# A change to a kernel

A Trainium2 kernel in raw Bass. Each change is traced through the code before it is run; then its result is given, and at the end why.

## The inputs

From the reference program:

~~~python
D_MODEL = 1024
BATCH = 1
SEQ = 256
DEPTH = 1
CTX_LEN = 256
GRID_W = 64
POOL_WINDOWS = (2, 4, 8, 16)
POOL_GROUPS = len(POOL_WINDOWS)
POOL_GROUP_DIM = 128
POOL_WIDTH = POOL_GROUPS * POOL_GROUP_DIM
GLA_HEADS = 4
GLA_DK = D_MODEL // 2
GLA_DV = D_MODEL
GLA_HK = GLA_DK // GLA_HEADS
GLA_HV = GLA_DV // GLA_HEADS
GLA_GATE_RANK = 16
GLA_GATE_NORMALIZER = 16.0
GLA_CHUNK = 64
N_BRANCHES = 2
IN_WIDTHS = (POOL_WIDTH, GLA_DK, GLA_DK, GLA_DV, GLA_DV, N_BRANCHES * D_MODEL, 2 * GLA_GATE_RANK)
IN_SPLITS = tuple(int(s) for s in np.cumsum(IN_WIDTHS)[:-1])
D_IN = int(sum(IN_WIDTHS))
N_GROUPS = 4
EXPERTS_PER_GROUP = 8
N_EXPERTS = N_GROUPS * EXPERTS_PER_GROUP
TOP_K_IN_GROUP = 2
D_EXPERT = D_MODEL // 2
MOD_CHUNKS = 6
EPS = 1e-6
DEPTH_2 = 2
HEAD_DIM = 64
N_MIXERS = 2
MOBA_HEADS = 16
MOBA_BLOCK = 256
MOBA_TOPK = 3
MOBA_Q_CHUNK = 32
DIL_GROUPS = ((128, 1), (512, 4), (2048, 16))
DIL_HEADS_PER_GROUP = 4
DIL_HEADS = DIL_HEADS_PER_GROUP * len(DIL_GROUPS)
def setup_inputs(seed=0):
    out = dict(first_inputs(seed))
    for name, value in second_inputs(seed + 1).items():
        if name != "x":
            out[name + "_2"] = value
    return out
def setup_inputs(seed=0):
    import zlib
    import numpy as np
    out = dict(_drawn_inputs(seed))
    spreads = {}
    factors = {'c_ctx': 3.33,
     'norm1_g': 3.456,
     'gla_a2_f': 3.613,
     'gla_a2_b': 3.747,
     'gla_onorm_g': 6.762,
     'pool_scale': 3.187,
     'router_grp_b': 64.0,
     'router_exp_b': 64.0,
     'norm2_g': 8.0}
    for name, (base, spread) in spreads.items():
        noise = np.random.default_rng([zlib.crc32(name.encode()), seed]).standard_normal(out[name].shape)
        drawn = base * np.exp(spread * noise) if base else spread * noise
        out[name] = jnp.asarray(drawn.astype(out[name].dtype))
    for name, factor in factors.items():
        out[name] = (out[name] * factor).astype(out[name].dtype)
    return out
~~~

## The kernel

This version passes the check below. Parts that the changes do not touch are left out, as marked.

~~~python
import numpy as np
import concourse.bass as bass
from concourse import mybir
from contextlib import ExitStack
P = 128
D = 1024
KT = D // P
T = 256
TT = T // P
CH = 64
NCH = T // CH
NH = 4
HV = 256
DK = NH * P
RANK = 16
POOLG = 4
WINDOWS = (2, 4, 8, 16)
NE, NG, EG = 32, 4, 8
DE = 512
FF = 4096
SLAB = 4096
# ... lines 22 to 28 left out
SLOTS = 32
CAP = SLOTS
SC_W = 384
def constants():
# ... lines 33 to 35 left out
    parts = {
# ... lines 37 to 41 left out
        "suf": (s > t) * inv, "pre": (s < t) * inv, "all": np.full((P, P), inv),
    }
    for g, w in enumerate(WINDOWS):
# ... lines 45 to 47 left out
        parts[f"pool{g}"] = inside / (hi - lo) - (s == t)
    freq = (1.0 / (10000.0 ** (np.arange(0, HD, 2, dtype=np.float32) / HD))).astype(np.float32)
    ang = np.arange(T, dtype=np.float32)[:, None] * freq[None, :]
# ... lines 51 to 57 stand in the diff
    at, cols, n = {}, [], 0
    for name, a in parts.items():
        a = np.asarray(a, np.float32)
        at[name] = (n, a.shape[1])
# ... lines 62 to 73 left out
CONST_AT, _ = constants()
# ... lines 75 to 85 left out
    kind, g = PRODUCTS[l][i]
    return (f"qkv{l}",) + divmod("qkv".index(kind) * GROUPS[l] + g, 2)
EXPERTS_PER_TURN = 4
# ... lines 89 to 96 stand in the diff
              ("w_in", 1): 3, ("w_in", 4): 0, ("mod", 5): 2, ("mod", 6): 3, ("mod", 7): 2, ("w_in", 0): 1, ("mod", 8): 3,
              ("mod", 9): 2, ("w_in", 5): 0, ("mod", 10): 3, ("mod", 11): 2, ("w_in", 6): 3, ("w_in", 7): 2, ("w_in", 8): 1,
              ("w_in", 9): 0, ("w_in", 10): 3, ("pool_br", 0): 2, ("gla_br", 0): 1, ("gla_br", 1): 0, ("w_o", 0): 3, ("w_o", 1): 2}
def slab_plan():
# ... lines 101 to 105 left out
    order += [("moe", s) for s in range(3 * NE)]
# ... lines 107 to 113 left out
def bank_plan():
# ... lines 115 to 142 left out
    for tt in range(TT):
        order += [("hT", 2 * tt, "A"), ("hT", 2 * tt + 1, "A"), ("router", tt, "A")]
    order += [("logits", 0, "V")]
    order += [("rank", 0, "V"), ("count", 0, "V")]
    order += [("moe", (turn, kind, j), o) for turn in range(TURNS) for kind, j, o in TURN]
    order += [("xT", (0, i), "V") for i in range(4)]
    for l in range(2):
        order += [("xT", (2 * l + 1, i), "V") for i in range(4)]
        order += [(f"ff{l}", i, "A") for i in range(FF // 256)]
        if l == 0:
            order += [("xT", (2, i), "V") for i in range(4)]
    return order
SLAB_AT = slab_plan()
_ORDER = bank_plan()
# ... lines 157 to 163 stand in the diff
    if _name == "moe":
        _slot = AHEAD_SLOTS[_s] if _s < AHEAD else MOE_SLOTS[(_s - AHEAD) % len(MOE_SLOTS)]
    elif _n < SLAB_AT["moe", 0]:
        _slot = MIXER_SLOT[_name, _s]
    else:
        _slot = RING - 1 - (_n - SLAB_AT["qkv0", 0]) % RING
# ... lines 170 to 198 left out
BANK_AT = {(name, i): n for n, (name, i, _) in enumerate(_ORDER)}
OWNER = [o for _, _, o in _ORDER]
def build(nc, a, out):
# ... lines 202 to 208 left out
    with ctx:
        def sem(name):
            return ctx.enter_context(nc.semaphore(name))
        def sb(name, shape):
            return ctx.enter_context(nc.sbuf_tensor(name, shape, F32))
        NC = sum(w for _, w in CONST_AT.values())
        const = sb("const", [P, NC])
        def C(name):
            o, w = CONST_AT[name]
            return const[:, o:o + w]
        ident, ones = C("ident"), C("ones")
# ... lines 220 to 236 stand in the diff
        sq = at(20 * K1, KT, T)
        squares = [at(o * K1, D) for o in (20, 21, 24, 25)]
        cT = at(22 * K1, KT, T)
# ... lines 240 to 247 left out
        xtok = at(28 * K1, TT, D)
        ctok = at(30 * K1, TT, D)
# ... lines 250 to 261 left out
        bc_g1, bc_sh2, bc_n2 = (at(o * K1, D) for o in (16, 17, 26))
        bc_gain2, bc_g2 = (at(ARENA - o * K1, D) for o in (1, 2))
        xres = at(22 * K1, TT, D)
        lgT = at(44 * K1 + 512, T)
        eq, key, one, two, next_ = (at(44 * K1 + 768 + TT * NE * i, TT, NG, EG) for i in range(5))
        m1, m2, km, geq, gkey, grp, gdiff, gexp, drop, w1_, w2_ = (at(45 * K1 + 128 + TT * NG * i, TT, NG) for i in range(11))
        gm, gkm, gsum = (at(45 * K1 + 256 + TT * i, TT) for i in range(3))
        tmp = at(28 * K1, TT, D)
        h2tok = at(30 * K1, TT, D)
        ttok = at(20 * K1, TT, D)
        o_ = 28 * K1
        pick = at(o_, TT, EXPERTS_PER_TURN * SLOTS)
# ... lines 274 to 284 stand in the diff
        dcol = at(44 * K1, TT, P)
        dcomb = at(44 * K1 + 256, T)
        def split_at(name, o, *dims):
            t = nc.alloc_sbuf_tensor_at(name, [P, int(np.prod(dims))], F32R, offset=arena_at + 4 * o)
            names = " ".join(f"x{i}" for i in range(len(dims)))
            return t[:, :].rearrange(f"p ({names}) -> p {names}", **{f"x{i}": d for i, d in enumerate(dims)})
        xhi = split_at("xhi", 18 * K1, KT, T)
        xlo = split_at("xlo", 16 * K1, KT, T)
        whi = split_at("whi", 24 * K1, WB, SLAB // 2)
        wlo = split_at("wlo", 28 * K1, WB, SLAB // 2)
        w3hi = split_at("w3hi", 36 * K1, SLAB // 2)
        w3lo = split_at("w3lo", 34 * K1, SLAB // 2)
        hres = at(20 * K1, TT, D)
        rsum_ = at(22 * K1, TT, D)
        fin_g = at(ARENA - K1, D)
# ... lines 300 to 361 left out
        OPENED = 2
        ring = ctx.enter_context(nc.psum_tensor("ring", [P, RB, 512], F32))
        acc = ctx.enter_context(nc.psum_tensor("acc", [P, TT, D], F32))
        consts_in = sem("consts_in")
        lr_in = sem("gate_rank_weights_in")
        pool_in = sem("pool_weights_in")
        router_in = sem("router_weights_in")
        ident_in = sem("identity_in")
        rows_in = sem("rows_in")
        tokens_in = {"x": sem("x_in"), "ctx": sem("ctx_in")}
        masks_in = sem("masks_in")
        landed = [sem(f"slab_landed{i}") for i in range(AHEAD)]
        used = sem("slab_used")
        bank_full = sem("bank_full")
        freed = {"V": sem("bank_freed_by_vector"), "A": sem("bank_freed_by_scalar")}
        bc_in = sem("broadcast_rows_in")
        bc2_in = sem("later_broadcast_rows_in")
        fin_in = sem("final_gain_in")
        x_again = sem("x_in_again")
        ln_in = [sem("mix_norm_rows_in"), sem("mlp_norm_rows_in")]
# ... lines 382 to 388 stand in the diff
        d_full = sem("dense_bank_full")
        d_act = sem("dense_scalar_done")
# ... lines 391 to 397 stand in the diff
        def freed_by(g):
            return freed[OWNER[g]], sum(o == OWNER[g] for o in OWNER[:g + 1])
        def moved(eng, name, i):
            eng.wait_ge(*freed_by(BANK_AT[name, i]))
        m0 = BANK_AT["moe", (0, "x", 0)]
        def mod_slot(s):
            return mod_row[:, MODS.index(s) % 2 if s in MODS else s % 2, :]
        def z_bank(t, tt):
            return bank_of("z", t) if tt == 0 else acc[:, t // 2, 512 * (t % 2):512 * (t % 2) + 512]
        def turn_bank(kind, j):
            return ring[:, (m0 + TURN_AT[kind, j]) % RB, :]
        def turn_full(it, kind, j):
            return it * len(TURN) + (m0 + TURN_AT[kind, j] + 1)
        def turn_moved(eng, it, kind, j, back=0):
            g = TURN_AT[kind, j]
            o = TURN[g][2]
            per = sum(x[2] == o for x in TURN)
            before = sum(x == o for x in OWNER[:m0]) - back * per + sum(x[2] == o for x in TURN[:g + 1])
            eng.wait_ge(freed[o], it * per + before)
# ... lines 417 to 428 left out
        def half_of(h):
            name, s, u = HALVES[h]
            src = slab_source(name, s)
# ... lines 432 to 460 left out
        def rotated_by(l, i):
            return G["rope_read"], sum(kind != "v" for kind, _ in (PRODUCTS[0] * l + PRODUCTS[l][:i + 1]))
        def product_read(eng, l, i):
            kind, g = PRODUCTS[l][i]
            if kind == "v":
                eng.wait_ge(G["value_ready"], groups_before(l, g) + 1)
            else:
                eng.wait_ge(*rotated_by(l, i))
        def product_bank(i):
            return acc[:, 0, 512 * (i % 2):512 * (i % 2) + 512]
        def output_bank(l):
            return ring[:, 0, :] if l == 0 else acc[:, 1, 0:512]
        def cross_bank(l, g):
            return ring[:, 1 if l == 0 else 1 + g, :]
        def slab_freed(n):
            name, s = SLABS[n]
# ... lines 477 to 483 stand in the diff
                bank_use = {0: ("u", 1), 1: ("qT", 1), 2: ("kc", 1), 3: ("v", 3), 4: ("v", 7)}[s]
            else:
                bank_use = ("mod_rows", s) if name == "mod" else ("ypool", 3)
            return bank_full, BANK_AT[bank_use] + 1
# ... lines 488 to 509 left out
        def view(n, k, w):
            return slot[SLOT_OF[n]][:, 0:k * w].rearrange("p (k n) -> p k n", k=k)
        block = ctx.enter_context(nc.Block())
        @block.sync
        def _(sp):
            def load(n, src):
                if BEFORE[n] is not None:
                    sp.wait_ge(*slab_freed(BEFORE[n]))
                sp.dma_start(view(n, src.shape[1], src.shape[2]), src).then_inc(landed[SLOT_OF[n]], 16)
            def expert_source(j, e):
# ... lines 520 to 526 stand in the diff
                if SLOT_OF[n] in PARTS:
                    for i, part in enumerate(parted):
                        sp.dma_start(part, src[:, SLAB // 2 * i:SLAB // 2 * (i + 1)]).then_inc(landed[SLOT_OF[n]], 16)
                else:
                    sp.dma_start(slot[SLOT_OF[n]], src).then_inc(landed[SLOT_OF[n]], 16)
            sp.dma_start(const[:, 0:P + 2], a["consts"][:, 0:P + 2]).then_inc(ident_in, 16)
            for dst, name in ((ctok, "ctx"), (xtok, "x")):
                sp.dma_start(dst, a[name][0].rearrange("(a p) n -> p a n", p=P)).then_inc(tokens_in[name], 16)
            moe0, per, ring_ = SLAB_AT["moe", 0], 12, len(MOE_SLOTS)
            looped = AHEAD + ring_
            def spread(dst, row, landing):
                sp.dma_start(dst, row.unsqueeze(0).to_broadcast([P, D])).then_inc(landing, 16)
            for (name, s), n in SLAB_AT.items():
# ... lines 540 to 547 left out
                if (name, s) == ("mod", 4):
                    sp.wait_ge(G["h_ready"], KT)
# ... lines 550 to 553 left out
                if (name, s) == ("w_in", 0):
# ... lines 555 to 557 left out
                    sp.dma_start(rb[NG:NG + NE, :], a["router_exp_b"].rearrange("o n -> n o")).then_inc(router_in, 16)
                if (name, s) == ("gla_br", 1):
                    sp.wait_ge(bank_full, BANK_AT["gate", 7] + 1)
                    sp.dma_start(xres, a["x"][0].rearrange("(a p) n -> p a n", p=P)).then_inc(x_again, 16)
                if (name, s) == ("w_in", 8):
                    sp.wait_ge(bank_full, BANK_AT["y1", 1] + 1)
# ... lines 564 to 566 left out
                if n == SLAB_AT["qkv0", 0] + RING:
                    sp.wait_ge(G["flag_ready"], 1)
                    with sp.If(sp.value_load(flag[0:1, 0:1]) > 0):
                        with sp.Fori(0, NE) as e:
                            sp.wait_ge(d_used, e + 1)
                            for j in range(3):
                                src = expert_source(j, e)
# ... lines 574 to 607 left out
        def _(act):
# ... lines 609 to 618 left out
            for name, n in VEC_ROWS:
                o = COL[name][0]
                src = a[name]
                while len(src.shape) > 1:
                    src = src[0]
# ... lines 624 to 670 left out
            for j in (2, 3):
                p_ = slice(32 * j, 32 * j + RANK)
# ... lines 673 to 686 left out
            def value_tokens(i):
                s, j = divmod(i, 4)
                dst = (vx, vc)[j // 2]
# ... lines 690 to 754 left out
            def token_std(n, tt, src, dst, eps, bias=0.0):
                act.activation(dst, src, ACT.Square, bias=bias, accum_out=lss[:, tt:tt + 1]).then_inc(G["ssq_ready"], 1)
                act.wait_ge(G["ssq_ready"], TT * n + tt + 1)
                act.activation(lstd[:, tt:tt + 1], lss[:, tt:tt + 1], ACT.Sqrt, bias=oeps[:, eps:eps + 1], scale=1.0 / D).then_inc(G["lstd_ready"], 1)
# ... lines 759 to 761 left out
            def residual_square(tt, q, n):
                f = slice(512 * q, 512 * q + 512)
                act.wait_ge(G["x1_ready"], n)
                if n > 2:
                    act.wait_ge(G["ssq_half"], n - 2)
                act.activation(at(44 * K1 + 512 * tt, 512), xres[:, tt, f], ACT.Square, accum_out=lsum[:, tt, q:q + 1]).then_inc(G["ssq_half"], 1)
            def residual_std(tt):
                act.wait_ge(G["ssq_half"], tt + 3)
                act.activation(lss[:, tt:tt + 1], lsum[:, tt, 0:1], ACT.Identity, bias=lsum[:, tt, 1:2]).then_inc(G["ssq_ready"], 1)
                act.wait_ge(G["ssq_ready"], tt + 1)
                act.activation(lstd[:, tt:tt + 1], lss[:, tt:tt + 1], ACT.Sqrt, bias=oeps[:, 0:1], scale=1.0 / D).then_inc(G["lstd_ready"], 1)
            def h_turned(i):
                tt, q = divmod(i, 2)
                b = take("hT", i).rearrange("p (k t) -> p k t", k=4)
                act.activation(hT[:, 4 * q:4 * q + 4, tt * P:(tt + 1) * P], b, ACT.Copy).then_inc(freed["A"], 1)
            def logits_out(tt):
                b = take("router", tt)[0:NG + NE, 0:P]
                act.activation(lgT[0:NG + NE, tt * P:(tt + 1) * P], b, ACT.Identity, bias=rb[:, 0:1]).then_inc(freed["A"], 1)
            def token_rows(tt):
                dst = ttok[:, tt, :].rearrange("p (k r) -> p r k", k=KT)
                act.activation(dst, h2tok[:, tt, :].rearrange("p (r k) -> p r k", k=KT), ACT.Copy).then_inc(G["ttok_ready"], 1)
# ... lines 783 to 795 left out
            token_rows(0)
            token_rows(1)
            act.wait_ge(G["lg_diff"], 1)
# ... lines 799 to 814 stand in the diff
                    act.wait_ge(d_full, e * 5 + 1)
                    act.activation(dcomb, d_bank(0)[:, 0:T], ACT.Copy).then_inc(d_act, 1)
                    for i in range(2):
                        act.wait_ge(d_full, e * 5 + (2 + 2 * i))
                        act.activation(dsilu[:, 2 * i:2 * i + 2, :], d_bank(1 + 2 * i).rearrange("p (k t) -> p k t", k=2), ACT.Silu).then_inc(d_act, 1)
            def x_high(n, i):
                tt, q = divmod(i, 2)
                b = take("xT", (n, i)).rearrange("p (k t) -> p k t", k=4)
                act.activation(xhi[:, 4 * q:4 * q + 4, tt * P:(tt + 1) * P], b, ACT.Copy).then_inc(G["xhi_ready"], 1)
            def layer_std(n, tt):
                act.wait_ge(G["centred_sum"], TT * (n - 1) + tt + 1)
# ... lines 826 to 832 stand in the diff
                x_high(0, i)
            split_hi(MIXER_HALVES + 1)
            for l in range(2):
# ... lines 836 to 839 left out
                def value(g):
                    i = PRODUCTS[l].index(("v", g))
                    act.wait_ge(*finished(h0 + i))
                    if g >= 2 or l:
                        act.wait_ge(G["weighted_done"], groups_before(l, g - 2) + 1)
                    b = product_bank(i).rearrange("p (a n) -> p a n", a=TT)
                    act.activation(vt[:, g % 2, :, :], b, ACT.Copy).then_inc(G["value_ready"], 1)
                def exps(g, j):
                    h = GROUP * g + j
                    act.wait_ge(G["max_ready"], heads_before(l, g) + j + 1)
                    act.activation(sc[:, j, 0:P], sc[:, j, 0:P], ACT.Exp, bias=nmax[:, 0, h:h + 1], accum_out=ssum[:, 0, h:h + 1])
                    act.activation(sc[:, j, P:SC_W], sc[:, j, P:SC_W], ACT.Exp, bias=nmax[:, 1, h:h + 1],
                                   accum_out=ssum[:, 1, h:h + 1]).then_inc(G["exp_ready"], 1)
                def turned_out(g, j):
                    act.wait_ge(G["turned_done"], heads_before(l, g) + j + 1)
                    before = g - 1 if l == 0 else g - 2
                    if before >= 0 or l:
                        act.wait_ge(G["weighted_done"], groups_before(l, max(before, -1)) + 1)
                    act.activation(pT[g % 2 if l else 0][:, j, :], ring[:, j, 0:SC_W], ACT.Copy).then_inc(G["pT_ready"], 1)
# ... lines 859 to 867 left out
                def unscaled(g):
                    act.wait_ge(G["weighted_done"], groups_before(l, g) + 1)
                    act.activation(att[:, g, :, :], output_bank(l).rearrange("p (a n) -> p a n", a=TT), ACT.Copy).then_inc(G["att_ready"], 1)
                def high(g):
                    act.wait_ge(G["crossed_done"], groups_before(l, g) + 1)
# ... lines 873 to 945 left out
        def _(dve):
# ... lines 947 to 961 left out
                    dve.tensor_tensor(in_half(lo, 1), of_half(raw, 1), in_half(hi.bitcast(F32), 1), ALU.subtract).then_inc(G["split_ready"], 1)
                else:
                    dve.tensor_tensor(lo, raw, hi.bitcast(F32), ALU.subtract).then_inc(G["split_ready"], 1)
# ... lines 965 to 974 left out
            dve.tensor_copy(cols[:, :], b[:, 0:NVEC]).then_inc(freed["V"], 1)
# ... lines 976 to 981 left out
            def mod_bc(s):
                b = take("mod_bc", s)
                dst = (bc_g1, bc_sh2, bc_gain2, bc_g2)[s // 2 - 2][:, 512 * (s % 2):512 * (s % 2) + 512]
                if s == 4:
                    dve.wait_ge(bc_in, 16 * 4)
                dve.tensor_tensor(dst, b, dst, ALU.add).then_inc(freed["V"], 1)
# ... lines 988 to 992 left out
                    dve.tensor_scalar(src[:, tt, :], src[:, tt, :], nstd[:, TT * n + tt:TT * n + tt + 1], None, ALU.mult).then_inc(G["tn_ready"], 1)
# ... lines 994 to 996 left out
                dve.tensor_copy(xT[:, 4 * q:4 * q + 4, tt * P:(tt + 1) * P], b).then_inc(freed["V"], 1)
# ... lines 998 to 1008 left out
                    dve.tensor_scalar(hT[:, kt, :], xT[:, kt, :], scale1[:, 0, kt:kt + 1], mod[:, kt, 0:1], ALU.mult, ALU.add).then_inc(G["h_ready"], 1)
            b = take("lr", 0)
            for j in range(2):
                p_ = slice(32 * j, 32 * j + RANK)
# ... lines 1013 to 1019 left out
                    dve.tensor_scalar(L[:, 2 * j + tt, :], z_bank(j, tt), 0.0, None, ALU.min).then_inc(freed["V"] if tt == 0 else v_step, 1)
# ... lines 1021 to 1030 left out
                    dve.tensor_tensor(v, v, ez[half][:, 2 * (st % 2):2 * (st % 2) + 2, :], ALU.subtract).then_inc(G["L_ready"], 1)
# ... lines 1032 to 1071 left out
                dve.tensor_tensor(dst, src, f.unsqueeze(3).to_broadcast([P, NH, f.shape[2], CH]), ALU.mult).then_inc(G["keys_ready"], 1)
# ... lines 1073 to 1079 left out
                dve.tensor_copy(full_[:, :, end, :], queries[:, :, end, :]).then_inc(G["keys_ready"], 1)
# ... lines 1081 to 1087 left out
            dve.tensor_tensor(hlo, hT, hhi.bitcast(F32), ALU.subtract).then_inc(G["hlo_ready"], 1)
# ... lines 1089 to 1097 left out
                    dve.tensor_copy(cross[:, h % 2, d, far], b[:, d, far]).then_inc(freed["V"], 1)
                dve.wait_ge(v_step, n_step[0])
                for k in range(2):
                    dve.tensor_tensor(cross[:, h % 2, k, P * k:P * k + P], diagonal[:, 0, k, :], diagonal[:, 1, k, :], ALU.add).then_inc(G["cross_ready"], 1)
# ... lines 1102 to 1109 left out
                dve.tensor_tensor(v, v, orstd[:, tt, :].unsqueeze(2).to_broadcast([P, NH, HV]), ALU.mult).then_inc(G["on_ready"], 1)
# ... lines 1111 to 1135 left out
                    dve.tensor_tensor(glo, gT, ghi.bitcast(F32), ALU.subtract).then_inc(G["glo_ready"], 1)
# ... lines 1137 to 1147 left out
                dve.tensor_tensor(zlo[:, v, :], sq[:, v, :], zhi[:, v, :].bitcast(F32), ALU.subtract).then_inc(G["zlo_ready"], 1)
# ... lines 1149 to 1156 left out
                dve.tensor_tensor(z, z, v, ALU.add).then_inc(G["z_ready"], 1)
# ... lines 1158 to 1171 left out
            half = [slice(512 * q, 512 * q + 512) for q in range(2)]
# ... lines 1173 to 1177 left out
                dve.tensor_tensor(xres[:, tt, f], tmp[:, tt, f], xres[:, tt, f], ALU.add).then_inc(G["x1_ready"], 1)
# ... lines 1179 to 1184 left out
                    dve.scalar_tensor_tensor(h2tok[:, tt, f], tmp[:, tt, f], lrstd[:, tt:tt + 1], bc_sh2[:, f], ALU.mult, ALU.add).then_inc(G["ht_ready"], 1)
# ... lines 1186 to 1210 left out
            dve.tensor_tensor(gdiff, lgg, of_tiles(gm), ALU.subtract).then_inc(G["lg_diff"], 1)
# ... lines 1212 to 1218 left out
            dve.scalar_tensor_tensor(next_, one, -3.0e38, lge, ALU.mult, ALU.add).then_inc(freed["V"], 1)
# ... lines 1220 to 1227 left out
            dve.tensor_tensor(chosen[:, :, :].rearrange(by_group, g=NG), eq, of_groups(grp), ALU.mult).then_inc(G["chosen_ready"], 1)
            dve.tensor_tensor(m2, m2, m1, ALU.subtract).then_inc(G["lg_diff"], 1)
            slot_row = C("slot")
            def picked(it):
                slots = slot_row[:, 0:SLOTS].unsqueeze(1).unsqueeze(1).to_broadcast([P, TT, EXPERTS_PER_TURN, SLOTS])
                at_ = pos[:, :, bass.ds(it * EXPERTS_PER_TURN, EXPERTS_PER_TURN)].unsqueeze(3).to_broadcast([P, TT, EXPERTS_PER_TURN, SLOTS])
                dve.tensor_tensor(pick.rearrange("p a (j s) -> p a j s", s=SLOTS), slots, at_, ALU.is_equal).then_inc(G["pick_ready"], 1)
            def weighed(it):
                for j in range(EXPERTS_PER_TURN):
                    for tt in range(TT):
                        e_ = bass.ds(it * EXPERTS_PER_TURN + j, 1)
                        dve.tensor_scalar(put[:, j, tt, :], slot_row, pos[:, tt, e_], comb[:, tt, e_], ALU.is_equal,
                                          ALU.mult).then_inc(G["put_ready"], 1)
            rank = take("rank", 0)[:, 0:TT * NE].rearrange("p (a e) -> p a e", a=TT)
            dve.wait_ge(G["chosen_ready"], 1)
            dve.tensor_tensor(pos[:, :, 0:NE], rank, chosen[:, :, :], ALU.mult).then_inc(freed["V"], 1)
            moved(dve, "rank", 0)
            picked(0)
            dve.wait_ge(G["rexp_ready"], 2)
# ... lines 1247 to 1253 left out
            dve.tensor_tensor(comb[:, :, 0:NE].rearrange(by_group, g=NG), one, of_groups(grp), ALU.mult).then_inc(G["comb_ready"], 1)
            dve.wait_ge(G["comb_ready"], 1)
            weighed(0)
            step(dve.scalar_tensor_tensor(over[:, :, :], pos[:, :, 0:NE], float(CAP), comb[:, :, 0:NE], ALU.is_gt, ALU.mult))
            dve.tensor_reduce(n_over[:, 0:1], take("count", 0)[:, 0:NE], AX.X, ALU.max).then_inc(freed["V"], 1)
            moved(dve, "count", 0)
# ... lines 1260 to 1288 stand in the diff
                    dve.tensor_copy(dcol, over[:, :, bass.ds(e, 1)].to_broadcast([P, TT, P])).then_inc(G["dcol_ready"], 1)
                    dve.wait_ge(d_landed, e * 48 + 48)
                    w2 = dslab[2].rearrange("p (k n) -> p k n", k=4)
                    dve.tensor_tensor(w2, w2, bc_g2.unsqueeze(1).to_broadcast([P, 4, D]), ALU.mult).then_inc(d_vec, 1)
                    for i in range(2):
                        dve.wait_ge(d_act, e * 3 + (2 + i))
                        v = dsilu[:, 2 * i:2 * i + 2, :]
                        dve.tensor_tensor(v, v, dcomb.unsqueeze(1).to_broadcast([P, 2, T]), ALU.mult).then_inc(G["dsilu_scaled"], 1)
                        dve.wait_ge(G["dsilu_scaled"], e * 2 + (i + 1))
                        dve.wait_ge(d_full, e * 5 + (3 + 2 * i))
# ... lines 1299 to 1306 stand in the diff
                b = bank_of("xT", (n, i)).rearrange("p (k t) -> p k t", k=4)
                dve.wait_ge(G["xhi_ready"], 4 * n + i + 1)
                v = xhi[:, 4 * q:4 * q + 4, tt * P:(tt + 1) * P].bitcast(F32)
                dve.tensor_tensor(xlo[:, 4 * q:4 * q + 4, tt * P:(tt + 1) * P], b, v, ALU.subtract).then_inc(freed["V"], 1)
            dve.wait_ge(fin_in, 16)
            for tt in range(TT):
                rstd(1, tt)
                for f in half:
                    dve.scalar_tensor_tensor(hres[:, tt, f], acc[:, tt, f], lrstd[:, tt:tt + 1], fin_g[:, f], ALU.mult, ALU.mult).then_inc(G["ht_ready"], 1)
# ... lines 1316 to 1319 left out
            def layer_norm(n, rows_, landing):
                def residual(tt):
# ... lines 1322 to 1331 left out
                    dve.tensor_scalar(nmean[:, tt:tt + 1], lsum[:, tt, 0:1], lsum[:, tt, 1:2], -1.0 / D, ALU.add,
                                      ALU.mult).then_inc(G["centred_sum"], 1)
                def scaled(tt):
                    dve.wait_ge(G["centred_sum"], TT * (n - 1) + tt + 1)
                    for f in half:
                        step(dve.scalar_tensor_tensor(hres[:, tt, f], rsum_[:, tt, f], nmean[:, tt:tt + 1], rows_[:, 0, f], ALU.add, ALU.mult))
                def shifted(tt):
                    rstd(n + 1, tt)
                    for f in half:
                        dve.scalar_tensor_tensor(hres[:, tt, f], hres[:, tt, f], lrstd[:, tt:tt + 1], rows_[:, 1, f], ALU.mult,
                                                 ALU.add).then_inc(G["ht_ready"], 1)
# ... lines 1343 to 1352 left out
            for l in range(2):
                h0 = HALF_AT[f"qkv{l}", 0, 0]
                ct, st = (C(n).unsqueeze(1).to_broadcast([P, 2, T]) for n in ("cos", "sin"))
                def rotary(i):
# ... lines 1357 to 1363 left out
                    dst = rot[:, "qk".index(kind), :, :]
                    scale = HD ** -0.5 if kind == "q" else 1.0
                    dve.scalar_tensor_tensor(by_cos, b, scale, ct, ALU.mult, ALU.mult)
                    dve.scalar_tensor_tensor(by_sin, b, scale, st, ALU.mult, ALU.mult).then_inc(G["rope_read"], 1)
                    dve.wait_ge(*rotated_by(l, i))
                    dve.tensor_tensor(dst[:, 0, :], by_cos[:, 0, :], by_sin[:, 1, :], ALU.subtract)
                    dve.tensor_tensor(dst[:, 1, :], by_cos[:, 1, :], by_sin[:, 0, :], ALU.add).then_inc(G["rot_ready"], 1)
                def masked(g, j):
# ... lines 1372 to 1375 left out
                    dve.tensor_tensor(sc[:, j, :], ring[:, j, 0:SC_W], masks[:, g if l else 0, :], ALU.add).then_inc(G["masked"], 1)
# ... lines 1377 to 1380 left out
                    dve.tensor_reduce(nmax[:, 1, h:h + 1], sc[:, j, P:SC_W], AX.X, ALU.max, negate=True).then_inc(G["max_ready"], 1)
# ... lines 1382 to 1391 left out
                    dve.tensor_tensor(by_head(att[:, g % 3, :, :]), src, f, ALU.mult).then_inc(G["scaled_ready"], 1)
# ... lines 1393 to 1404 left out
                    dve.tensor_tensor(attlo[:, v, :], b, atthi[:, v, :].bitcast(F32), ALU.subtract).then_inc(G["attlo_ready"], 1)
# ... lines 1406 to 1452 left out
                    dve.tensor_tensor(grouped(f12), over_groups(least[:, :, :]), grouped(n12), ALU.subtract).then_inc(G["share_diff"], 1)
# ... lines 1454 to 1480 left out
                    dve.tensor_tensor(v, v, v, ALU.mult).then_inc(G["hid_ready"], 1)
# ... lines 1482 to 1486 left out
                    dve.tensor_copy(hi, v3).then_inc(G["hid_ready"], 1)
                    dve.wait_ge(G["hid_ready"], 3 * c + 2)
                    dve.tensor_tensor(hidlo[:, i % HB, :, :], v3, hi.bitcast(F32), ALU.subtract).then_inc(G["hid_ready"], 1)
# ... lines 1490 to 1498 left out
        def _(pe):
# ... lines 1500 to 1508 left out
            def full(ins):
                ins.then_inc(bank_full, 1)
            def done(ins):
                ins.then_inc(used, 1)
            def turn(name, i, src, tt, q):
# ... lines 1514 to 1543 left out
            def first_half(b, h, n):
                _, wh, wl = half_of(h)
                pe.wait_ge(G["whi_ready"], h + 1)
                for w, x in ((wh, xhi), (wh, xlo), (wl, xhi)):
                    if w is wl:
                        pe.wait_ge(G["split_ready"], h + 1)
                    for kt in range(KT):
# ... lines 1551 to 1554 left out
                        for j in range(2):
                            ins = pe.matmul(b[:, j * T:(j + 1) * T], w[:, kt, j * P:(j + 1) * P], x[:, kt, :],
                                            start=(w is wh and x is xhi and kt == 0 and j == 0), stop=(w is wl and kt == KT - 1),
                                            skip_group_check=True)
# ... lines 1559 to 1583 left out
            def mod_bc(s):
# ... lines 1585 to 1644 left out
            for tt in range(TT):
                for j in range(4):
                    p_ = slice(32 * j, 32 * j + RANK + 1)
# ... lines 1648 to 1706 left out
            def crossings(h):
                for d in range(2):
                    b = bank("sT", (h, d))
                    for n in range(NCH):
                        q_ = dec[:, 0, d, h, n * CH:(n + 1) * CH]
                        j = n if d == 0 else NCH - 1 - n
                        first = j * (j - 1) // 2 - (0 if d == 0 else n + 1)
# ... lines 1714 to 1782 left out
            def z_ready(kt):
# ... lines 1784 to 1795 left out
            def turned_tile(i):
                pe.wait_ge(G["ht_ready"], i + 1)
# ... lines 1798 to 1806 left out
            pe.wait_ge(G["x1_ready"], 3)
# ... lines 1808 to 1822 left out
            pe.wait_ge(G["x1_ready"], 4)
            opened(1)
            pe.wait_ge(G["chosen_ready"], 1)
            b = bank("rank", 0)
            pe.matmul(b[:, 0:NE], C("upto"), chosen[:, 0, :], start=True, stop=True)
            pe.matmul(b[:, NE:2 * NE], C("upto"), chosen[:, 1, :], start=True, stop=False)
            full(pe.matmul(b[:, NE:2 * NE], ones, chosen[:, 0, :], start=False, stop=True))
            b = bank("count", 0)
            pe.matmul(b[:, 0:NE], ones, chosen[:, 0, :], start=True, stop=False)
            full(pe.matmul(b[:, 0:NE], ones, chosen[:, 1, :], start=False, stop=True))
            s0 = SLAB_AT["moe", 0]
            pe.wait_ge(G["ttok_ready"], 2)
            def experts(it, first):
                def t_bank(kind, j):
                    g = TURN_AT[kind, j] - RB
# ... lines 1838 to 1844 stand in the diff
                        pe.wait_ge(landed[at_slot], 16 * NTH[n] * PARTS.get(at_slot, 1))
# ... lines 1846 to 1854 stand in the diff
                    for kt in range(4):
                        for tt in range(TT):
                            f = (4 * q + kt) * P
# ... lines 1858 to 1873 stand in the diff
                            b = t_bank("w", q)
                            for i in range(2):
                                for tt in range(TT):
# ... lines 1877 to 1911 stand in the diff
                    pe.wait_ge(d_landed, e * 48 + 48)
                    pe.wait_ge(G["dcol_ready"], e + 1)
                    w1, w3 = (dslab[j].rearrange("p (k n) -> p k n", k=KT) for j in range(2))
# ... lines 1915 to 1931 left out
            for l in range(2):
                h0 = HALF_AT[f"qkv{l}", 0, 0]
                def project(i, kt):
                    kind, g = PRODUCTS[l][i]
                    if i == 0:
                        if kt == 0:
                            first_half(product_bank(0), h0, 2 * l).then_inc(G["projected"], 1)
# ... lines 1939 to 1943 left out
                    for j in range(2):
                        o, first, last = b[:, j * T:(j + 1) * T], kt == 0 and j == 0, kt == KT - 1
# ... lines 1946 to 1955 left out
                def scores(g):
# ... lines 1957 to 1962 left out
                    for tt, keys in ((0, P), (1, T)):
                        o = slice(P * tt, P * tt + keys)
                        for half in range(2):
                            for j in range(GROUP):
                                p_ = slice(32 * j, 32 * j + 32)
# ... lines 1968 to 1976 left out
                def weighted(g, j):
# ... lines 1978 to 1982 left out
                    b, p_ = output_bank(l), pT[g % 2 if l else 0][:, j, :]
# ... lines 1984 to 2114 left out
~~~

## The check

Each version is built for the chip and then run in the instruction-level simulator with its race detector on. The run must end, and the outputs must be finite and agree with the reference within bounds. A version can fail by a data race, a semaphore race, a deadlock, NaN or inf, wrong values, a read of memory that it has not written, or a refusal by the build. The simulator fills memory that was never written with NaN and refuses most reads of bytes that still belong to an earlier tile.

## Change 1, to the kernel above

~~~diff
--- before.py
+++ after.py
@@ -51,7 +51,6 @@
     parts["cos"] = np.tile(np.cos(ang).astype(np.float32).T, (4, 1))
     parts["sin"] = np.tile(np.sin(ang).astype(np.float32).T, (4, 1))
     parts["slot"] = np.broadcast_to(t % SLOTS + 1, (P, P))
-    parts["fold"] = (s % SLOTS) == (t % SLOTS)
     parts["selb"] = np.broadcast_to((s[:, :1] % 32 == 0) * 1.0, (P, P))
     parts["desc4"] = np.broadcast_to(np.arange(4, 0, -1.0), (P, 4))
     parts["desc8"] = np.broadcast_to(np.arange(8, 0, -1.0), (P, 8))
@@ -89,8 +88,7 @@
 TURNS = NE // EXPERTS_PER_TURN
 TURN = [("x", 0, "A"), ("x", 1, "V")]
 for _j in range(EXPERTS_PER_TURN):
-    TURN += [("up1", _j, "A"), ("up3", _j, "V")] + [("w", 0, "A"), ("w", 1, "V")] * (_j == 0)
-    TURN += [("t1", _j, "A"), ("t3", _j, "V"), ("down0", _j, "V"), ("down1", _j, "V")]
+    TURN += [("up", _j, "V")] + [("w", 0, "A"), ("w", 1, "V")] * (_j == 0) + [("down", _j, "V")]
 TURN_AT = {(kind, j): n for n, (kind, j, _) in enumerate(TURN)}
 MODS = (0, 2, 1, 3)
 MIXER_SLOT = {("mod", 0): 0, ("mod", 2): 1, ("mod", 1): 2, ("mod", 3): 3, ("w_in", 2): 0, ("w_in", 3): 1, ("mod", 4): 2,
@@ -157,7 +155,8 @@
 SLABS = list(SLAB_AT)
 RING, AHEAD = 4, 9
 MOE_SLOTS = (6, 1, 0, 3, 2, 7)
-AHEAD_SLOTS = MOE_SLOTS + (4, 5, 8)
+AHEAD_SLOTS = MOE_SLOTS + (5, 4, 8)
+EXPERT_SLABS = ("moe_w3", "moe_w1", "moe_w2")
 PARTS = {8: 2}
 SLOT_OF, NTH, BEFORE, _held = [], [], [], {}
 for _n, (_name, _s) in enumerate(SLABS):
@@ -220,17 +219,19 @@
         K1 = 1024
         ARENA = 45 * K1 + 9 * SC_W
         arena_at = -(-nc.sbuf_base // 32) * 32
-        slots_mem = sb("slots", [P, 16 * K1])
-        arena = sb("arena", [P, ARENA - 16 * K1])
+        LOW = 44 * K1
+        arena = sb("arena", [P, LOW])
+        above = sb("above", [P, ARENA - LOW])
         def at(o, *dims):
             n = int(np.prod(dims))
             assert o + n <= ARENA
             names = " ".join(f"x{i}" for i in range(len(dims)))
-            v = slots_mem[:, o:o + n] if o + n <= 16 * K1 else arena[:, o - 16 * K1:o - 16 * K1 + n]
+            v = arena[:, o:o + n] if o + n <= LOW else above[:, o - LOW:o - LOW + n]
             if len(dims) == 1:
                 return v
             return v.rearrange(f"p ({names}) -> p {names}", **{f"x{i}": d for i, d in enumerate(dims)})
-        slot = [at(SLAB * i, SLAB) for i in range(RING)] + [at(o * K1, SLAB) for o in (32, 36, 24, 40)]
+        slot_at = [SLAB * i for i in range(RING)] + [o * K1 for o in (32, 36, 24, 40)]
+        slot = [at(o, SLAB) for o in slot_at]
         parted = [at(16 * K1, SLAB // 2), at(22 * K1, SLAB // 2)]
         xT = at(16 * K1, KT, T)
         hT = at(18 * K1, KT, T)
@@ -274,11 +275,11 @@
         put = at(o_ + 256, EXPERTS_PER_TURN, TT, P)
         putT = at(o_ + 1280, EXPERTS_PER_TURN, T)
         xs = at(o_ + 2304, KT, EXPERTS_PER_TURN, SLOTS)
-        h1 = at(o_ + 3328, DE)
-        s1 = at(o_ + 3840, 4, SLOTS)
+        gain = at(o_ + 3328, D // 4)
+        hid = at(o_ + 3584, P)
+        s1 = at(o_ + 3840, P)
         hidT = at(o_ + 3968, 4, SLOTS)
-        h3 = at(44 * K1, DE)
-        ys = at(44 * K1 + 512, D)
+        ys = at(44 * K1, D // 4)
         dslab = [at((30 + 4 * j) * K1, SLAB) for j in range(3)]
         dhid = at(42 * K1, 4, T)
         dsilu = at(43 * K1, 4, T)
@@ -382,7 +383,6 @@
         summed = sem("accumulated_half_done")
         acc_full = sem("token_tile_accumulated")
         acc_final = sem("experts_accumulated")
-        used0 = sem("expert_added_to_first_tile")
         column_done = sem("first_columns_of_second_tile_accumulated")
         d_landed = sem("dense_slabs_landed")
         d_used = sem("dense_expert_used")
@@ -391,7 +391,7 @@
         d_vec = sem("dense_hidden_ready")
         v_step = sem("vector_step")
         a_step = sem("scalar_step")
-        names = "x1_ready ssq_ready lstd_ready centred_sum ht_ready hid_ready hhi_ready hlo_ready ghi_ready glo_ready zhi_ready zlo_ready abs_ready L_ready lr_ones whi_ready split_ready xhi_ready xlo_ready atthi_ready chosen_ready flag_ready pick_ready put_ready dcol_ready dsilu_scaled scol_zero scol_ready square_ready nstd_ready tn_ready mod_ready c_ready z2_ready exp1_ready lr_part keys_ready cross_ready h_ready ez_ready ostd_ready on_ready z_ready lg_diff rexp_ready comb_ready ssq_half out_stored eps_ready ttok_ready projected rope_read rot_ready value_ready scored masked max_ready exp_ready turned_done pT_ready weighted_done att_ready share_diff share_exp scaled_ready crossed_done attlo_ready".split()
+        names = "x1_ready ssq_ready lstd_ready centred_sum ht_ready hid_ready hhi_ready hlo_ready ghi_ready glo_ready zhi_ready zlo_ready abs_ready L_ready lr_ones whi_ready split_ready xhi_ready xlo_ready atthi_ready chosen_ready flag_ready pick_ready put_ready dcol_ready dsilu_scaled scol_zero scol_ready square_ready nstd_ready tn_ready mod_ready c_ready z2_ready exp1_ready lr_part keys_ready cross_ready h_ready ez_ready ostd_ready on_ready z_ready lg_diff rexp_ready comb_ready ssq_half out_stored eps_ready ttok_ready gain_ready s1_ready hidT_ready projected rope_read rot_ready value_ready scored masked max_ready exp_ready turned_done pT_ready weighted_done att_ready share_diff share_exp scaled_ready crossed_done attlo_ready".split()
         G = {n: sem(n) for n in names}
         def bank_of(name, i):
             return ring[:, BANK_AT[name, i] % RB, :]
@@ -477,7 +477,7 @@
             if name == "moe":
                 e, j = divmod(s, 3)
                 turn, e = divmod(e, EXPERTS_PER_TURN)
-                return bank_full, BANK_AT["moe", (turn, ("up1", "up3", "down1")[j], e)] + 1
+                return bank_full, BANK_AT["moe", (turn, ("up", "up", "down")[j], e)] + 1
             if (name, s, 0) in HALF_AT:
                 return G["split_ready"], max(h for h, (nm, s_, _) in enumerate(HALVES) if (nm, s_) == (name, s)) + 1
             if name == "w_in":
@@ -520,7 +520,7 @@
                 w = a[("moe_w1", "moe_w3", "moe_w2")[j]][0]
                 return w[bass.ds(e, 1), :, :].rearrange("e (k p) n -> p (e k) n", p=P)
             def expert_rows(j, e):
-                w = a[("moe_w1", "moe_w3", "moe_w2")[j]][0]
+                w = a[EXPERT_SLABS[j]][0]
                 return w[bass.ds(e, 1), :, :].rearrange("e (p k) n -> p (e k n)", p=P)
             def load_expert(n, j, e):
                 src = expert_rows(j, e)
@@ -799,16 +799,21 @@
             act.activation(gexp, gdiff, ACT.Exp).then_inc(G["rexp_ready"], 1)
             act.wait_ge(G["lg_diff"], 2)
             act.activation(drop, m2, ACT.Exp).then_inc(G["rexp_ready"], 1)
+            moved(act, "mod_bc", 11)
+            act.wait_ge(G["ttok_ready"], 2)
+            for g in range(4):
+                p_ = slice(32 * g, 32 * g + 32)
+                act.activation(gain[p_, :], bc_g2[p_, D // 4 * g:D // 4 * (g + 1)], ACT.Copy).then_inc(G["gain_ready"], 1)
             with act.Fori(0, TURNS) as it:
-                def out_of(kind, j, dst, b, func=ACT.Copy):
+                def out_of(kind, j, dst, b):
                     act.wait_ge(bank_full, turn_full(it, kind, j))
-                    act.activation(dst, b, func).then_inc(freed["A"], 1)
+                    act.activation(dst, b, ACT.Copy).then_inc(freed["A"], 1)
                 out_of("x", 0, xs[:, 0:4, :, :], turn_bank("x", 0).rearrange("p (k j s) -> p k j s", k=4, j=EXPERTS_PER_TURN))
                 for j in range(EXPERTS_PER_TURN):
-                    out_of("up1", j, h1.rearrange("p (f r) -> p r f", f=4), turn_bank("up1", j).rearrange("p (r f) -> p r f", f=4))
+                    act.wait_ge(bank_full, turn_full(it, "up", j))
+                    act.activation(s1, turn_bank("up", j)[:, 0:P], ACT.Silu).then_inc(G["s1_ready"], 1)
                     if j == 0:
                         out_of("w", 0, putT[:, 0:2, :], turn_bank("w", 0).rearrange("p (j t) -> p j t", j=2))
-                    out_of("t1", j, s1, turn_bank("t1", j).rearrange("p (k s) -> p k s", k=4)[:, :, 0:SLOTS], ACT.Silu)
             act.wait_ge(G["flag_ready"], 1)
             with act.If(act.value_load(flag[0:1, 0:1]) > 0):
                 with act.Fori(0, NE) as e:
@@ -826,7 +831,7 @@
                 token_std(n + 1, tt, rsum_[:, tt, :], squared[1 - n % 2], 1, bias=nmean[:, tt:tt + 1])
             square_roots()
             for tt in range(TT):
-                act.wait_ge(acc_final, tt + 1)
+                act.wait_ge(acc_final, 1)
                 token_std(1, tt, acc[:, tt, :], squared[1], 0)
             split_hi(MIXER_HALVES)
             for i in range(4):
@@ -1260,29 +1265,28 @@
             dve.tensor_scalar(flag[:, :], n_over[:, 0:1], float(CAP), None, ALU.is_gt).then_inc(G["flag_ready"], 1)
             dve.wait_ge(G["flag_ready"], 1)
             overflow = dve.value_load(flag[0:1, 0:1])
+            dve.wait_ge(G["gain_ready"], 4)
             with dve.Fori(0, TURNS) as it:
                 def out_of(kind, j, dst, b):
                     dve.wait_ge(bank_full, turn_full(it, kind, j))
                     dve.tensor_copy(dst, b).then_inc(freed["V"], 1)
                 out_of("x", 1, xs[:, 4:8, :, :], turn_bank("x", 1).rearrange("p (k j s) -> p k j s", k=4, j=EXPERTS_PER_TURN))
                 for j in range(EXPERTS_PER_TURN):
-                    out_of("up3", j, h3.rearrange("p (f r) -> p r f", f=4), turn_bank("up3", j).rearrange("p (r f) -> p r f", f=4))
+                    by_row = "p (r f) -> p f r"
+                    dve.wait_ge(G["s1_ready"], it * EXPERTS_PER_TURN + (j + 1))
+                    dve.tensor_tensor(hid.rearrange("p (f r) -> p f r", f=4), s1.rearrange(by_row, f=4),
+                                      turn_bank("up", j)[:, P:2 * P].rearrange(by_row, f=4), ALU.mult).then_inc(freed["V"], 1)
+                    turn_moved(dve, it, "up", j)
+                    dve.transpose(hidT.rearrange("p f s -> p (f s)"), hid).then_inc(G["hidT_ready"], 1)
                     if j == 0:
                         out_of("w", 1, putT[:, 2:4, :], turn_bank("w", 1).rearrange("p (j t) -> p j t", j=2))
-                    dve.wait_ge(bank_full, turn_full(it, "t3", j))
-                    turn_moved(dve, it, "t1", j)
-                    b = turn_bank("t3", j).rearrange("p (k s) -> p k s", k=4)[:, :, 0:SLOTS]
-                    dve.tensor_tensor(hidT, s1, b, ALU.mult).then_inc(freed["V"], 1)
-                    for half_ in range(2):
-                        dve.wait_ge(bank_full, turn_full(it, f"down{half_}", j))
-                        f = slice(512 * half_, 512 * half_ + 512)
-                        dve.tensor_tensor(ys[:, f], turn_bank(f"down{half_}", j), bc_g2[:, f], ALU.mult).then_inc(freed["V"], 1)
+                    dve.wait_ge(bank_full, turn_full(it, "down", j))
+                    dve.tensor_tensor(ys, turn_bank("down", j)[:, 0:D // 4], gain, ALU.mult).then_inc(freed["V"], 1)
                     if j == 0:
                         picked(it + 1)
                         weighed(it + 1)
-            dve.wait_ge(used0, NE)
+            dve.wait_ge(used, OPENED + NE)
             with dve.If(overflow > 0):
-                dve.wait_ge(used, OPENED + NE)
                 dve.sem_inc(d_used, 1)
                 with dve.Fori(0, NE) as e:
                     dve.wait_ge(d_used, e + 1)
@@ -1299,8 +1303,6 @@
                         b = d_bank(2 + 2 * i).rearrange("p (k t) -> p k t", k=2)
                         dve.tensor_tensor(dhid[:, 2 * i:2 * i + 2, :], v, b, ALU.mult).then_inc(d_vec, 1)
                 dve.wait_ge(d_used, NE + 1)
-            dve.sem_inc(acc_final, 1)
-            dve.wait_ge(used, OPENED + NE)
             dve.sem_inc(acc_final, 1)
             def x_low(n, i):
                 tt, q = divmod(i, 2)
@@ -1838,7 +1840,7 @@
                     prev = TURN[g]
                     turn_moved(pe, it, prev[0], prev[1], back=int(g < 0))
                     return turn_bank(kind, j)
-                def t_slab(j, part, k, w):
+                def arrived(j, part):
                     n = s0 + 3 * j + part + (0 if first else 3 * EXPERTS_PER_TURN)
                     at_slot = SLOT_OF[n]
                     if first:
@@ -1846,9 +1848,16 @@
                     else:
                         turns_later = 16 * 3 * EXPERTS_PER_TURN // len(MOE_SLOTS)
                         pe.wait_ge(landed[at_slot], it * turns_later + (16 * NTH[n] - turns_later))
+                    return at_slot
+                def up_slabs(j):
+                    at3, at1 = (slot_at[arrived(j, part)] for part in range(2))
+                    both = arena[:, at1:2 * at3 - at1].rearrange("p (s n) -> p s n", s=2)
+                    return [[both[:, :, DE * kt + P * g:DE * kt + P * (g + 1)] for g in range(4)] for kt in range(KT)]
+                def down_slab(j):
+                    at_slot = arrived(j, 2)
                     parts = parted if at_slot in PARTS else [slot[at_slot]]
-                    rows_ = k // len(parts)
-                    return [p_[:, w * i:w * i + w] for p_ in parts for i in range(rows_)]
+                    rows_ = [p_[:, D * i:D * (i + 1)] for p_ in parts for i in range(4 // len(parts))]
+                    return [[w[:, D // 4 * g:D // 4 * (g + 1)] for g in range(4)] for w in rows_]
                 pe.wait_ge(G["pick_ready"], it + 1)
                 for q in range(2):
                     b = t_bank("x", q)
@@ -1858,16 +1867,16 @@
                             ins = pe.matmul(b[:, kt * P:(kt + 1) * P], ttok[:, tt, f:f + P], pick[:, tt, :], start=(tt == 0), stop=(tt == 1))
                     full(ins)
                 for j in range(EXPERTS_PER_TURN):
-                    for part, kind in enumerate(("up1", "up3")):
-                        w = t_slab(j, part, KT, DE)
-                        b = t_bank(kind, j)
-                        if j == 0 and part == 0:
-                            turn_moved(pe, it, "x", 0)
-                            turn_moved(pe, it, "x", 1)
-                        for kt in range(KT):
-                            g = kt % 4
-                            ins = pe.matmul(b[32 * g:32 * g + 32, :], xs[:, kt, j, :], w[kt], start=(kt < 4), stop=(kt >= 4))
-                        full(ins)
+                    w = up_slabs(j)
+                    b = t_bank("up", j)
+                    if j == 0:
+                        turn_moved(pe, it, "x", 0)
+                        turn_moved(pe, it, "x", 1)
+                    for kt in range(KT):
+                        for g in range(4):
+                            o = b[32 * g:32 * g + 32, 0:2 * P].rearrange("p (s f) -> p s f", s=2)
+                            ins = pe.matmul(o, xs[:, kt, j, :], w[kt][g], start=(kt == 0), stop=(kt == KT - 1))
+                    full(ins)
                     if j == 0:
                         pe.wait_ge(G["put_ready"], it * 8 + 8)
                         for q in range(2):
@@ -1877,35 +1886,25 @@
                                     o = i * T + tt * P
                                     ins = pe.transpose(b[:, o:o + P], put[:, 2 * q + i, tt, :], ident)
                             full(ins)
-                    for src, kind, up in ((h1, "t1", "up1"), (h3, "t3", "up3")):
-                        turn_moved(pe, it, up, j)
-                        b = t_bank(kind, j)
-                        for f in range(4):
-                            ins = pe.matmul(b[:, f * P:f * P + SLOTS], src[:, f * P:(f + 1) * P], C("fold")[:, 0:SLOTS], start=True, stop=True)
-                        full(ins)
-                    w = t_slab(j, 2, 4, D)
-                    turn_moved(pe, it, "t3", j)
-                    for half in range(2):
-                        b = t_bank(f"down{half}", j)
-                        for f in range(4):
-                            ins = pe.matmul(b[32 * f:32 * f + 32, :], hidT[:, f, :], w[f][:, 512 * half:512 * half + 512], start=True, stop=True)
-                        full(ins)
-                    turn_moved(pe, it, "down0", j)
+                    w = down_slab(j)
+                    b = t_bank("down", j)
+                    pe.wait_ge(G["hidT_ready"], it * EXPERTS_PER_TURN + (j + 1))
+                    for f in range(4):
+                        for g in range(4):
+                            ins = pe.matmul(b[32 * g:32 * g + 32, 0:D // 4], hidT[:, f, :], w[f][g], start=(f == 0), stop=(f == 3))
+                    full(ins)
                     turn_moved(pe, it, "w", j // 2)
-                    for half in range(2):
-                        f = slice(512 * half, 512 * half + 512)
-                        if half == 1:
-                            turn_moved(pe, it, "down1", j)
-                        for tt in range(TT):
-                            ins = pe.matmul(acc[:, tt, f], putT[:, j, tt * P:(tt + 1) * P], ys[:, f], start=False, stop=True, skip_group_check=True)
-                            if half == 1 and tt == 0:
-                                ins.then_inc(used0, 1)
+                    turn_moved(pe, it, "down", j)
+                    for i in range(2):
+                        for g in range(4):
+                            tt, p_ = (g + i) % 2, slice(32 * g, 32 * g + 32)
+                            ins = pe.matmul(acc[:, tt, D // 4 * g:D // 4 * (g + 1)], putT[p_, j, tt * P:(tt + 1) * P], ys[p_, :],
+                                            start=False, stop=True, skip_group_check=True)
                     done(ins)
             experts(0, True)
             with pe.Fori(0, TURNS - 1) as turn_:
                 experts(turn_ + 1, False)
-            turn_moved(pe, TURNS - 1, "down0", EXPERTS_PER_TURN - 1)
-            turn_moved(pe, TURNS - 1, "down1", EXPERTS_PER_TURN - 1)
+            turn_moved(pe, TURNS - 1, "down", EXPERTS_PER_TURN - 1)
             pe.wait_ge(G["flag_ready"], 1)
             with pe.If(pe.value_load(flag[0:1, 0:1]) > 0):
                 with pe.Fori(0, NE) as e:
~~~

### Trace

1. The diff in order:
   - Constant "fold" is dropped.
   - TURN shrinks to one "up" and one "down" bank per expert.
   - AHEAD_SLOTS swaps slots 4 and 5. EXPERT_SLABS makes the load order w3, w1, w2.
   - The split of the arena moves from 16K to 44K elements, and `slot_at` is added.
   - Buffers `gain`, `hid`, `s1` and `ys` are re-laid.
   - `used0` is dropped. `gain_ready`, `s1_ready` and `hidT_ready` are added.
   - `slab_freed` uses the new kinds.
   - ScalarE copies `gain` and applies Silu. `acc_final` is waited at 1.
   - VectorE multiplies, transposes and scales.
   - TensorE gets `up_slabs`, `down_slab` and row-tiled writes into `acc`.

2. Space. `put` ends at o_+1280, `putT` at +2304, `xs` at +3328, `gain` at +3584, `hid` at +3712. `s1` takes 3840..3968 and `hidT` 3968..4096. These are disjoint and stop at 32K, where slot 4 starts. `ys` is 44K..44K+256, entirely in `above`. The arena's total growth is zero. Printed buffers such as `dsilu` (43K..44K) and slot 7 (40K..44K) stop at LOW. Views on left-out lines cannot be checked for straddling 44K.

3. Does the strided weight view fit? Slots start at 0, 4K, 8K, 12K, 32K, 36K, 24K, 40K.
   - Expert 0 has w3 in slot 6 (24K) and w1 in slot 1 (4K). `both` is 4K..44K, exactly LOW, with a step of 20K.
   - Expert 1 has slots 3 and 2 (12K, 8K), view 8K..16K.
   - Expert 2 has slots 5 and 4 (36K, 32K), view 32K..40K, which is why the swap was made.
   - Expert 3 returns to 6 and 1, expert 4 to 3 and 2.

   s=0 is w1 and s=1 is w3, so the Silu half is columns 0:128. The step of 20480 elements fits the 16-bit field that the Trainium skill's SBUF page describes. The dense path still uses `expert_source`, with w1, w3, w2 unchanged.

4. Algebra.
   - Up: quadrant g, column c holds hidden 128g+c over 32 slots. With c=4r+f, `hid` puts it at 32f+r.
   - The 32x32 block transposes, as the skill's VectorE page describes them, give hidT[32g+r, f, slot] = hidden 4(32g+r)+f = 4p+f. `expert_rows` stores w2 row 4p+k on partition p, so f matches k. In slot 8, rows 0,1 lie in the first part and 2,3 in the second.
   - Down: quadrant g holds output columns 256g..256g+255, and `gain` holds the same columns of `bc_g2` on that quadrant.
   - `slot_row` repeats every 32, so putT[32g+s] selects slot s in every quadrant. The final product contracts 32 rows of one quadrant. The values agree.

5. PSUM flags. In "up", each g starts at kt==0 and in "down" at f==0. Zero regions are bank × quadrant by the PSUM page, so the four quadrants are independent. All 128 rows of columns 0:256 are written before being read.

6. Banks. TURN is x0, x1, up0, w0, w1, down0, up1, down1, up2, down2, up3, down3: 12 entries against 28 before. `acc` takes four banks, so the ring has at most four; both lengths divide by 4. V owns 10, A owns 2. With Vb the V total before m0, first-turn waits are: x0 at Vb-10+7 = Vb-3, x1 at Vb-2 (logits), up0 at Vb-1 (rank), w0 at Vb (count). These are the bank predecessors. The router bank under x0 was drained before `chosen_ready`. VectorE's order x1, up0, w1, down0 and ScalarE's x0, w0 match TURN.

7. Could `s1` be overwritten early? up1 waits for up0's release (position 2). up2 waits for w1 (position 4), not up1. However, TensorE has already issued down1 after `hidT_ready`, which follows the multiply. `s1` and `hid` are safe, the next turn included. `hidT` is rewritten only after VectorE saw down j full. `ys` is rewritten only after down j+1 is full, and matmuls complete in order, so the prior reads ended.

8. Same-bank readers. ScalarE reads up 0:128; VectorE reads 128:256 only after `s1_ready`. The hid-to-transpose dependency is covered by `turn_moved(dve, it, "up", j)`. Each VectorE instruction has one PSUM input.

9. `gain` lies inside `h2tok` (30K..32K). `token_rows` readers are covered by `ttok_ready` 2, TensorE's by `lg_diff`, which needs the logits. `bc_g2` is written by `mod_bc` 10 and 11, covered by `moved(act, "mod_bc", 11)`. VectorE waits `gain_ready` 4, which four copies meet. `ys` shares bytes with ScalarE's 44K scratch, written earlier on ScalarE and thus ordered by the same wait.

10. Cycle search, turn 0. TensorE fills x0, x1, up0, w0. w1 waits only for x0's copy. ScalarE does Silu then w0, VectorE multiplies, transposes, copies w1. TensorE then gets `hidT_ready` 1. Last trip: it=7, j=3 waits 32, and 32 transposes exist. `used` reaches OPENED+32. One `acc_final` increment meets the wait of 1; a left-out wait for 2 cannot be judged.

11. Row tiles in `acc`. Banks in issue order are, for i=0: g0→0, g1→2, g2→1, g3→3; for i=1: g0→2, g1→0, g2→3, g3→1. Each group of four has distinct banks. But g1 (i=0) and g0 (i=1) are different row tiles on bank 2 with no semaphore between. The PSUM page says different row tiles must not write one bank at the same time. The second g0 uses the row strip of the first, which was issued before g1, so the overlap margin is a few nanoseconds. This remains open: neither queue order nor a wait closes it, and nothing printed shows the simulator modelling it.

12. Slab loads. The three kinds map to up, up, down, so each slot is reused after its last reader. A later turn waits 16*NTH+32*(it-1), right for 12 slabs over 6 slots. Any left-out load guard tied to slab numbers 6 or 7 cannot be tested.

13. Weighing: algebra, counts and buffer reuse close. The riskiest new access is the row-tiled `acc` write of step 11. The alternating `tt, p_ = (g + i) % 2, ...` separates banks among any four consecutive matmuls, though not strictly across all tiles. The forecast is a pass, with a PSUM conflict as the main alternative.

Verdict before the run: it passes the check (chance of passing: 70 in 100).

### Result

The version failed with a data race.

~~~text
PsumBankConflict: PSUM bank conflict (core 0): PE WRITE(acc) and the earlier PE WRITE(acc) both use PSUM bank 6, partitions 0-31, and nothing orders them: the earlier instruction is PE instruction #1544 and engine PE is only synchronized with PE instructions through #1542. PSUM collision: two Tensor Engine matmuls from different row tiles (stationary operands at SBUF partitions 32 and 0, tiling mode 32x128) write the same PSUM bank quadrant (partitions 0-127 and 0-127) without ordering. The PE array runs different row tiles of one tiling mode concurrently; on trn2 this is NRT error 1004 (PSUM_COLLISION) at 4 or more fp32 columns per matmul and silently wrong sums at 1-2 columns.
Prior Instruction I-4775 :  PE Matmult out=[dt.float32@acc_set+1280:[[2048, 128], [1, 256]]] in=[dt.float32@above_set+143360:[[4480, 32], [1, 256]], dt.float32@arena_set+1471872:[[45056, 32], [1, 128]]] start_tensor_calc=False stop_tensor_calc=True tile_size=(32, 128) tile_position=(32, 0) 
Current Instruction I-4778 :  PE Matmult out=[dt.float32@acc_set+1024:[[2048, 128], [1, 256]]] in=[dt.float32@above_set:[[4480, 32], [1, 256]], dt.float32@arena_set+30080:[[45056, 32], [1, 128]]] start_tensor_calc=False stop_tensor_calc=True tile_size=(32, 128) tile_position=(0, 0) 
~~~

## Trying a fix

Step 11 found it. `acc_set+1280` is g=1 of pass i=0, at row 32; `acc_set+1024` is g=0 of i=1, at row 0. Both are in bank 6. PE #1544 lies past the last ordered #1542. A completion wait must separate the passes.

~~~diff
--- before.py
+++ after.py
@@ -384,4 +384,5 @@
         acc_full = sem("token_tile_accumulated")
         acc_final = sem("experts_accumulated")
+        first_pass = sem("first_pass_of_expert_accumulated")
         column_done = sem("first_columns_of_second_tile_accumulated")
         d_landed = sem("dense_slabs_landed")
@@ -1901,4 +1902,7 @@
                             ins = pe.matmul(acc[:, tt, D // 4 * g:D // 4 * (g + 1)], putT[p_, j, tt * P:(tt + 1) * P], ys[p_, :],
                                             start=False, stop=True, skip_group_check=True)
+                        if i == 0:
+                            ins.then_inc(first_pass, 1)
+                            pe.wait_ge(first_pass, it * EXPERTS_PER_TURN + (j + 1))
                     done(ins)
             experts(0, True)
~~~

Each pass touches four distinct banks, and matmuls complete in order, so one increment on g=3 covers pass i=0. The next expert's passes follow its `turn_moved(pe, it, "down", j)`, which postdates the previous `acc` writes. The count is one per expert, 32 in all, and cannot deadlock. One semaphore is added. The main risk is a later fault in slab loads or the final layers that this stop hid. Chance of passing: 80 in 100.

The patched version passed the check.

The pass confirms the cause in the simulator; the patched version was not run on a chip. The patch cures the fault: the last matmul of pass i=0 signals `first_pass`, and pass i=1 waits for it, so every bank of `acc` is free before its second write. It gives up the overlap of the two passes and keeps the rest of the change. The next expert was already ordered through its "down" bank, so no other printed place needs mending.

## Why change 1 failed

The Trainium skill's PSUM page gives the rule: different row tiles must not write one bank × quadrant at the same time, and software has to order them. Before the change, `putT[:, j, ...]` and `ys[:, f]` used all 128 rows, so the accumulation had no separate row tiles.

A chip is exposed too: the page measured error 1004 at four or more columns, and these writes have 256. This exact sequence was not run on one.

The trace in hindsight. Step 11 listed the banks correctly and named the failing pair. It then left the matter open with "nothing printed shows the simulator modelling it", and step 13 ranked it below a pass. The check, however, runs a race detector, and the result reports this conflict as a data race.

The "margin" of a few nanoseconds protects nothing. The skill's TensorE page shows row tiles starting about 4 ns apart, so the second g0 can start when the first g0 ends while g1 is still writing. Distinct banks within each group of four are not an ordering between the groups. Step 13 also claims too much with "any four consecutive matmuls": by step 11's own list, the second to fifth go to banks 2, 1, 3 and 2. The counts in steps 3, 6 and 12 (44K view end, ten V banks, 32 per turn) recount correctly, and the patched version passes with them unchanged.

To carry over. When a change splits a matmul's contraction into row tiles, list the PSUM bank of each write and require a completion wait or an explicit drain between any two different row tiles of one tiling mode that share a bank × quadrant. A distance of three matmuls in the queue is not such a wait.
